# A change to a kernel

A Trainium2 kernel in Tile for eight cores. Each change is traced through the code before it is run; then its result is given, and at the end why.

## The inputs

From the reference program:

~~~python
D_MODEL = 1024
BATCH = 1
SEQ = 1024
DEPTH = 1
CHUNK = 64
HEAD_DIM = 64
RWKV_WIDTH = D_MODEL // 2
RWKV_HEADS = RWKV_WIDTH // HEAD_DIM
SC_WIDTH = D_MODEL // 4
SC_KERNEL = 3
CF_WIDTH = D_MODEL // 4
CF_KERNEL = 31
MIX_WIDTH = RWKV_WIDTH + SC_WIDTH + CF_WIDTH
IN_WIDTH = 3 * RWKV_WIDTH + 3 * SC_WIDTH + 2 * CF_WIDTH
DECAY_RANK = 64
ICLR_RANK = 64
GATE_RANK = 128
FFN_HIDDEN = ((8 * D_MODEL + 3 * 256 - 1) // (3 * 256)) * 256
NORM_EPS = 1e-6
LN_EPS = 1e-5
GN_EPS = 64e-5
kernel_name = "hymba_rwkv7_shortconv_conformer_trunk"
_drawn_inputs = setup_float32
def setup_float32(seed: int = 0) -> dict:
    key = jax.random.key(0)
    ks = iter(jax.random.split(key, 40))
    nrm = lambda shape, s: jax.random.normal(next(ks), shape, jnp.float32) * s
    unif = lambda shape: jax.random.uniform(next(ks), shape, jnp.float32)
    L = DEPTH
    return {
        "x": nrm((BATCH, SEQ, D_MODEL), 1.0),
        "w_in": nrm((L, D_MODEL, IN_WIDTH), D_MODEL ** -0.5),
        "mu_rkv": unif((L, 3 * RWKV_WIDTH)),
        "mu_wag": unif((L, 3, D_MODEL)),
        "w0": nrm((L, RWKV_WIDTH), 0.5),
        "w1": nrm((L, D_MODEL, DECAY_RANK), D_MODEL ** -0.5),
        "w2": nrm((L, DECAY_RANK, RWKV_WIDTH), 0.5 * DECAY_RANK ** -0.5),
        "a0": nrm((L, RWKV_WIDTH), 0.5),
        "a1": nrm((L, D_MODEL, ICLR_RANK), D_MODEL ** -0.5),
        "a2": nrm((L, ICLR_RANK, RWKV_WIDTH), 0.5 * ICLR_RANK ** -0.5),
        "g1": nrm((L, D_MODEL, GATE_RANK), D_MODEL ** -0.5),
        "g2": nrm((L, GATE_RANK, RWKV_WIDTH), GATE_RANK ** -0.5),
        "k_k": 0.85 + nrm((L, RWKV_WIDTH), 0.05),
        "k_a": 1.0 + nrm((L, RWKV_WIDTH), 0.05),
        "r_k": nrm((L, RWKV_HEADS, HEAD_DIM), 0.1),
        "lnx_g": 1.0 + nrm((L, RWKV_WIDTH), 0.05),
        "lnx_b": nrm((L, RWKV_WIDTH), 0.01),
        "sc_conv_w": nrm((L, SC_KERNEL, SC_WIDTH), SC_KERNEL ** -0.5),
        "cf_conv_w": nrm((L, CF_KERNEL, CF_WIDTH), CF_KERNEL ** -0.5),
        "cf_conv_b": nrm((L, CF_WIDTH), 0.01),
        "cf_ln_g": 1.0 + nrm((L, CF_WIDTH), 0.05),
        "cf_ln_b": nrm((L, CF_WIDTH), 0.01),
        "w_o": nrm((L, MIX_WIDTH, D_MODEL), MIX_WIDTH ** -0.5),
        "w_gate": nrm((L, D_MODEL, FFN_HIDDEN), D_MODEL ** -0.5),
        "w_up": nrm((L, D_MODEL, FFN_HIDDEN), D_MODEL ** -0.5),
        "w_down": nrm((L, FFN_HIDDEN, D_MODEL), FFN_HIDDEN ** -0.5),
        "pre_mix_g": 1.0 + nrm((L, D_MODEL), 0.05),
        "post_mix_g": 1.0 + nrm((L, D_MODEL), 0.05),
        "pre_ffn_g": 1.0 + nrm((L, D_MODEL), 0.05),
        "post_ffn_g": 1.0 + nrm((L, D_MODEL), 0.05),
    }
def setup_float32(seed=0):
    import zlib
    import numpy as np
    out = dict(_drawn_inputs(seed))
    spreads = {}
    factors = {'k_k': 64.0,
     'lnx_b': 21.553,
     'cf_conv_b': 7.924,
     'cf_ln_g': 2.705,
     'cf_ln_b': 22.234,
     'w1': 3.142,
     'w2': 3.128,
     'k_a': 3.255,
     'lnx_g': 4.107}
    for name, (base, spread) in spreads.items():
        noise = np.random.default_rng([zlib.crc32(name.encode()), seed]).standard_normal(out[name].shape)
        drawn = base * np.exp(spread * noise) if base else spread * noise
        out[name] = __import__('jax').numpy.asarray(drawn.astype(out[name].dtype))
    for name, factor in factors.items():
        out[name] = (out[name] * factor).astype(out[name].dtype)
    return out
def setup_inputs():
    return {k: jnp.asarray(v).astype(jnp.bfloat16) for k, v in setup_float32(0).items()}
~~~

## The kernel

This version passes the check below. Parts that the changes do not touch are left out, as marked.

~~~python
import numpy as np
import ml_dtypes
from concourse import mybir
from concourse.libnrt import PhysicalAddress, get_dma_mask_from_physical
from concourse.libnrt_rust import logical_to_physical_core_id
import concourse.bass as bass
AF = mybir.ActivationFunctionType
ALU = mybir.AluOpType
BF = mybir.dt.bfloat16
F32 = mybir.dt.float32
AX = mybir.AxisListType
G8 = [list(range(8))]
# ... lines 13 to 26 left out
def const_table():
    s = np.arange(128)[:, None]
    t = np.arange(128)[None, :]
    cols = {}
    cols["idn"] = (s == t)
    lo = (s <= 63).astype(np.float32)
    cols["tin"] = -((s <= t).astype(np.float32) - lo)
    cols["tex"] = -((s < t).astype(np.float32) - lo)
    b16 = (s // 16) == (t // 16)
# ... lines 36 to 44 stand in the diff
    e = np.zeros((128, 64))
    e[np.arange(128), np.arange(128) % 64] = 1
    cols["eye"] = e
    for bs in (16, 32, 64):
        odd = [c for c in range(128) if (c // bs) % 2 == 1]
        m = ((s // bs) % 2 == 0) & ((t // bs) == (s // bs) + 1)
        cols["mz%d" % bs] = m[:, odd]
    cols["hl"] = -np.concatenate([1 - lo, lo], axis=1)
    off, out, o = {}, [], 0
    for k, v in cols.items():
        v = np.broadcast_to(np.asarray(v, dtype=np.float32), (128, np.asarray(v).shape[1]))
        off[k] = (o, o + v.shape[1])
        o += v.shape[1]
        out.append(v)
    return np.concatenate(out, axis=1).astype(ml_dtypes.bfloat16), off
def kernel(tc, ins, outs):
    nc = tc.nc
    V, S, PE, PL, SP = nc.vector, nc.scalar, nc.tensor, nc.gpsimd, nc.sync
    pid = SP.partition_id()
    tab, off = const_table()
# ... lines 65 to 69 left out
    pers = tc.alloc_tile_pool(name="pers", bufs=1)
    rw = tc.alloc_tile_pool(name="rw", bufs=1)
    early = tc.alloc_tile_pool(name="early", bufs=1, side="right")
    conv = tc.alloc_tile_pool(name="conv", bufs=1, side="right")
    ps = tc.alloc_tile_pool(name="ps", bufs=6, space=bass.MemoryType.PSUM)
    ps2 = tc.alloc_tile_pool(name="ps2", bufs=2, space=bass.MemoryType.PSUM)
    def T(pool, shape, dt, name, **k):
        return pool.tile(shape, dt, name=name, **k)
    def bank(name):
        return ps.tile([128, 512], F32, name=name, tag="b")
    def bank2(name):
        return ps2.tile([128, 512], F32, name=name, tag="cp")
    def bankb(name):
        return ps.tile([128, 1024], BF, name=name, tag="b")
    S.preload_act_table_set("natural_log_exp_and_others")
    ct = T(pers, [128, tab.shape[1]], BF, "ct")
    def cst(n):
        a, b = off[n]
        return ct[:, a:b]
# ... lines 89 to 93 left out
    r1 = T(early, [128, 128], BF, "r1")
# ... lines 95 to 101 left out
    PL.dma_start(out=r1[32:40, :], in_=ins["pre_ffn_g"][0].rearrange("(a p) -> a p", p=128))
    PL.dma_start(out=r1[40:46, :], in_=ins["sc_conv_w"][0].rearrange("k (a p) -> (k a) p", p=128))
    PL.dma_start(out=r1[46:108, :], in_=ins["cf_conv_w"][0].rearrange("k (a p) -> (k a) p", p=128))
    PL.dma_start(out=r1[108:110, :], in_=ins["cf_conv_b"][0].rearrange("(a p) -> a p", p=128))
    PL.dma_start(out=r1[110:112, :], in_=ins["cf_ln_g"][0].rearrange("(a p) -> a p", p=128))
    PL.dma_start(out=r1[112:114, :], in_=ins["cf_ln_b"][0].rearrange("(a p) -> a p", p=128))
    xt = []
    for i in range(8):
        t_ = early.tile([128, 1024], BF, name="xt%d" % i)
# ... lines 111 to 117 left out
    wwa = T(early, [128, 8, 128], BF, "wwa")
    SP.dma_start(out=wwa[:, :, 0:64], in_=ins["w1"][0].rearrange("(a p) n -> p a n", p=128))
    SP.dma_start(out=wwa[:, :, 64:128], in_=ins["a1"][0].rearrange("(a p) n -> p a n", p=128))
    wg1 = T(early, [128, 8, 128], BF, "wg1")
# ... lines 122 to 124 left out
        src = ins[n][0] if n == "r_k" else ins[n][0].unsqueeze(0)
        PL.dma_start(out=r2[3 + j:4 + j, 0:64], in_=src)
# ... lines 127 to 138 left out
    wo = T(pers, [128, 8, 1024], BF, "wo")
# ... lines 140 to 142 left out
        l_ = [SP.dma_start(out=wo[:, b, :],
                           in_=ins["w_o"][0][0:512, :].rearrange("(R b p) n -> b R p n", b=4, p=16)[b]) for b in range(4)]
# ... lines 145 to 147 left out
        l_.append(SP.dma_start(out=gpo[:], in_=ins["post_mix_g"][0].partition_broadcast(128)))
        l_.append(SP.dma_start(out=gpf[:], in_=ins["post_ffn_g"][0].partition_broadcast(128)))
# ... lines 150 to 157 left out
        t_ = T(pers, [128, 1], F32, name)
# ... lines 159 to 164 left out
    idn = cst("idn")
    pT = T(pers, [128, 128], F32, "pT")
    pTb = T(pers, [128, 32], BF, "pTb")
    def sigmoid(dst, src, shape, name, bias=0.0, pool=rw, scale=-1.0):
        e_ = T(pool, shape, F32, name + "_e")
        S.activation(out=e_[:], in_=src, func=AF.Exp, scale=scale, bias=bias)
        S.activation(out=e_[:], in_=e_[:], func=AF.Ln, bias=1.0)
        S.activation(out=dst, in_=e_[:], func=AF.Exp, scale=-1.0)
# ... lines 173 to 179 left out
    dg = T(conv, [128, 68, 128], BF, "dg")
# ... lines 181 to 183 left out
    wwa1 = T(early, [128, 8, 128], BF, "wwa1")
    wg11 = T(early, [128, 8, 128], BF, "wg11")
    rkv = [T(rw, [128, 4, 128], BF, n) for n in ("r_eo", "k_eo", "v_eo")]
    gpre = pTb[:, 24:32]
    ET = mybir.EngineType
# ... lines 189 to 191 left out
        S.activation(out=rsx[:, i:i + 2], in_=ssx[:, i:i + 2], func=AF.Ln, scale=1.0 / 1024, bias=eps_rms)
        S.activation(out=rsx[:, i:i + 2], in_=rsx[:, i:i + 2], func=AF.Exp, scale=-0.5)
    def norm_scale(i):
        for k in (i, i + 1):
            V.tensor_scalar(out=xt[k][:], in0=xt[k][:], scalar1=rsx[:, k:k + 1], scalar2=None, op0=ALU.mult)
    def tr_pair(i):
        bs_ = []
        for k in (i, i + 1):
            b_ = bankb("trx%d" % k)
# ... lines 201 to 204 left out
    def evac_pair(bs_):
        for k, b_ in bs_:
            V.tensor_copy(out=hT[:, :, 1 + k * 128:1 + (k + 1) * 128], in_=b_[:].rearrange("p (a t) -> p a t", a=8))
    def proj_mm(q, h):
        b_ = bank("pj%d%d" % (q, h))
        for a in range(8):
            for p in range(2):
                rhs = hT[:, a, h * 512 + p * 128:h * 512 + p * 128 + 512].rearrange("p (c t) -> p c t", t=256)[:, :, 0:129]
                PE.matmul(b_[p * 64:(p + 1) * 64, 0:258].rearrange("p (c t) -> p c t", t=129),
                          lhsT=wrkv[:, a, q * 64:(q + 1) * 64], rhs=rhs, start=(a == 0), stop=(a == 7))
        return b_
    def proj_ev(q, h, b_):
        pm = rw.tile([128, 2, 129], BF, name="pm", tag="pm", bufs=2)
        src = b_[:, 0:258].rearrange("p (c t) -> p c t", t=129)
        S.activation(out=pm[:], in_=src, func=AF.Copy, scale=mu_q[q])
# ... lines 220 to 226 stand in the diff
        S.activation(out=junk[0:32, :], in_=xh[:], func=AF.Square, accum_out=sso[0:32, 1:2])
        S.activation(out=rso[:], in_=sso[:], func=AF.Ln, scale=1.0 / 1024, bias=eps_rms)
        S.activation(out=rso[:], in_=rso[:], func=AF.Exp, scale=-0.5)
        b0 = bankb("pr0")
        PE.transpose(b0[:, 0:32], r1[0:32, :], idn[0:32, 0:32])
        V.tensor_copy(out=pTb[:], in_=b0[:, 0:32])
        V.tensor_tensor(out=rso[0:32, 1:2], in0=rso[0:32, 1:2], in1=flag[:], op=ALU.mult)
        V.tensor_scalar(out=xno[:], in0=xo[:], scalar1=rso[:, 0:1], scalar2=None, op0=ALU.mult)
        V.tensor_scalar(out=xnh[:], in0=xh[:], scalar1=rso[0:32, 1:2], scalar2=None, op0=ALU.mult)
# ... lines 236 to 239 left out
        bh = bankb("trh")
        for a in range(8):
            PE.transpose(bh[:, a * 32:(a + 1) * 32], xnh[:, a * 128:(a + 1) * 128], idn[0:32, 0:32])
        norm_scale(0)
        V.tensor_tensor(out=hTo[:, :, 32:160], in0=bo[:].rearrange("p (a t) -> p a t", a=8),
                        in1=gpre.unsqueeze(2).to_broadcast([128, 8, 128]), op=ALU.mult)
        V.tensor_tensor(out=hTo[:, :, 0:32], in0=bh[:, 0:256].rearrange("p (a t) -> p a t", a=8),
# ... lines 247 to 252 stand in the diff
        t2 = tr_pair(2)
        norm_sq(4)
        PL.tensor_tensor(out=wrkv[:], in0=wrkv[:], in1=PL_scaled, op=ALU.mult)
        norm_scale(4)
# ... lines 257 to 273 stand in the diff
        b_ = bankb("pr2")
        PE.transpose(b_[:, 0:16], r2[:], idn[0:16, 0:16])
        V.tensor_copy(out=p2[:], in_=b_[:, 0:16])
        mu_q = [p2[:, i:i + 1] for i in range(3)]
        a0_, kk_, ka_, rk_, lg_, lb_ = [p2[:, i:i + 1] for i in (4, 5, 6, 7, 8, 9)]
        p3 = T(rw, [128, 8], F32, "p3")
        for i in range(3):
            V.tensor_scalar(out=p3[:, i:i + 1], in0=mu_q[i], scalar1=-1.0, scalar2=1.0, op0=ALU.mult, op1=ALU.add)
        V.tensor_scalar(out=p3[:, 3:4], in0=a0_, scalar1=-1.0, scalar2=None, op0=ALU.mult)
        V.tensor_scalar(out=p3[:, 4:5], in0=kk_, scalar1=-1.0, scalar2=None, op0=ALU.mult)
# ... lines 284 to 289 stand in the diff
        pk0 = proj_mm(1, 0)
        lh = bank("lh")
        for j, (wA, wB) in enumerate(((wwa, wwa1), (wg1, wg11))):
            o_ = lh[:, j * 128:(j + 1) * 128]
            for a in range(8):
                PE.matmul(o_, lhsT=wA[:, a, :], rhs=hTo[:, a, 32:160], start=(a == 0), stop=False)
# ... lines 296 to 302 left out
    V.tensor_scalar(out=lsend[0:64, 0, :], in0=tw[:], scalar1=2.0, scalar2=-1.0, op0=ALU.mult, op1=ALU.add)
    V.tensor_copy(out=lsend[64:128, 0, :], in_=lh[64:128, 0:128])
    sigmoid(lsend[:, 1, :], lh[:, 128:256], [128, 128], "tg", pool=early)
    with tc.collective(replica_groups=G8, shared_outs=[lall[:]], sems=1) as cc:
        (recv,) = cc.sems
        inc = cc.remote_dma_broadcast_einops(lall[:].rearrange("p r j c -> p r (j c)"),
# ... lines 309 to 315 stand in the diff
        after(d_, trig)
    proj_ev(1, 0, pk0)
    for q, h in ((2, 1), (1, 1), (0, 0), (0, 1)):
        proj_ev(q, h, proj_mm(q, h))
    Zfs = {}
    for bs in (16, 32, 64):
        Zfs[bs] = T(rw, [128, 8, 128], BF, "Zf%d" % bs)
        PL.memset(Zfs[bs][:], 0.0)
    r_, k_, v_ = [t_[:].rearrange("p i t -> p (i t)") for t_ in rkv]
    def EO(name, dt=BF):
        t_ = T(rw, [128, 512], dt, name)
        return t_
# ... lines 328 to 333 left out
    S.activation(out=ze[:], in_=zb[:], func=AF.Exp, scale=-1.0)
    S.activation(out=ze[:], in_=ze[:], func=AF.Ln, bias=1.0)
    S.activation(out=sg[:].rearrange("p c j -> p (c j)"), in_=ze[:], func=AF.Exp, scale=-1.0, bias=mhalf)
# ... lines 337 to 342 left out
    for c in range(8):
        p, i = c % 2, c // 2
        o_ = dnp[p * 64:(p + 1) * 64, i:i + 1]
        if c > 0:
            PE.matmul(o_, lhsT=sg[:, c - 1, :], rhs=hl[:, 0:1], start=True, stop=False)
        PE.matmul(o_, lhsT=sg[:, c, :], rhs=hl[:, 1:2], start=(c == 0), stop=True)
    E1, E2, E3 = EO("E1"), EO("E2"), EO("E3")
    S.activation(out=E1[:], in_=cin[:], func=AF.Exp)
    S.activation(out=E2[:], in_=cin[:], func=AF.Exp, scale=-1.0)
    S.activation(out=E3[:], in_=cex[:], func=AF.Exp)
    Dn = T(rw, [128, 4], F32, "Dn")
    S.activation(out=Dn[:], in_=dnp[:, 0:4], func=AF.Exp)
    def lora2(rhs_j, w_, name):
        b2 = bank(name)
# ... lines 357 to 364 left out
    gg = EO("gg")
    S.copy(out=gg[:], in_=gb[:])
    sq = EO("sq")
    S.activation(out=sq[:], in_=k_, func=AF.Square, scale=kk_)
# ... lines 369 to 371 left out
    S.activation(out=ri[:], in_=ssk[:], func=AF.Ln)
    S.activation(out=ri[:], in_=ri[:], func=AF.Exp, scale=-0.5)
    tk = EO("tk")
    V.scalar_tensor_tensor(out=tk[:], in0=ri[:], scalar=1e12, in1=k_, op0=ALU.min, op1=ALU.mult)
    AR = T(rw, [128, 4, 256], BF, "AR")
    def eo3(t_):
        return t_.rearrange("p (i t) -> p i t", i=4)
    V.scalar_tensor_tensor(out=AR[:, :, 0:128], in0=eo3(tk[:]), scalar=nkk, in1=eo3(E3[:]), op0=ALU.mult, op1=ALU.mult)
    aE2 = EO("aE2")
    V.tensor_tensor(out=aE2[:], in0=aa[:], in1=E2[:], op=ALU.mult)
    Bt = EO("Bt")
    V.scalar_tensor_tensor(out=Bt[:], in0=tk[:], scalar=kk_, in1=aE2[:], op0=ALU.mult, op1=ALU.mult)
    k2 = EO("k2")
    V.tensor_scalar(out=k2[:], in0=aa[:], scalar1=ka_, scalar2=omka, op0=ALU.mult, op1=ALU.add)
    V.tensor_tensor(out=k2[:], in0=k2[:], in1=k_, op=ALU.mult)
    Kt = EO("Kt")
    V.tensor_tensor(out=Kt[:], in0=k2[:], in1=E2[:], op=ALU.mult)
    V.tensor_tensor(out=AR[:, :, 128:256], in0=eo3(r_), in1=eo3(E1[:]), op=ALU.mult)
    def to_tok(src3, name):
        b2 = bankb("tt" + name)
        for i in range(4):
            PE.transpose(b2[:, i * 128:(i + 1) * 128], src3[:, i, :], idn)
        return b2
    vt = T(rw, [128, 8, 64], BF, "vt")
    b_ = to_tok(rkv[2][:], "v")
    vsum = T(rw, [128, 8], F32, "vsum")
    b3 = b_[:, 0:512].rearrange("p (c j) -> p c j", j=64)
# ... lines 399 to 459 stand in the diff
            for a in range(8):
                PE.matmul(b2[:, cb_ * 160:(cb_ + 1) * 160], lhsT=wsc[:, a, i * 256 + cb_ * 128:i * 256 + cb_ * 128 + 128],
                          rhs=hTo[:, a, :], start=(a == 0), stop=(a == 7))
# ... lines 463 to 468 left out
    V.tensor_tensor(out=uc[:], in0=val, in1=sgc[:], op=ALU.mult)
    ub = proj(2)
    us = T(conv, [128, 2, 160], BF, "us")
    S.copy(out=us[:], in_=ub)
    gc = proj(1)
    V.tensor_tensor(out=us[:], in0=gc, in1=us[:], op=ALU.mult)
    gbp = proj(0)
    gbs = T(conv, [128, 2, 128], BF, "gbs")
    S.copy(out=gbs[:], in_=gbp[:, :, 32:160])
    scT = T(pers, [128, 2, 128], BF, "scT")
    cfT = T(pers, [128, 2, 128], BF, "cfT")
    b2 = bank2("cvs")
# ... lines 481 to 484 left out
    V.tensor_tensor(out=scT[:], in0=b2[:, 0:256].rearrange("p (c t) -> p c t", c=2), in1=gbs[:], op=ALU.mult)
    b2 = bank2("cvc")
# ... lines 487 to 492 left out
        S.activation(out=cu[:, cb_, :], in_=b2[:, cb_ * 128:(cb_ + 1) * 128], func=AF.Identity, bias=pT[:, 108 + cb_:109 + cb_])
    b2 = bank2("cmean")
# ... lines 495 to 497 left out
    V.tensor_tensor(out=xc[:], in0=cu[:], in1=b2[:, 0:128].unsqueeze(1).to_broadcast([128, 2, 128]), op=ALU.subtract)
    xq = T(conv, [128, 2, 128], BF, "xq")
    S.activation(out=xq[:], in_=xc[:], func=AF.Square)
    b2 = bank2("cvar")
# ... lines 502 to 504 left out
    S.activation(out=rc[:], in_=b2[:, 0:128], func=AF.Ln, bias=eps_ln)
    S.activation(out=rc[:], in_=rc[:], func=AF.Exp, scale=-0.5)
    V.tensor_tensor(out=xc[:], in0=xc[:], in1=rc[:].unsqueeze(1).to_broadcast([128, 2, 128]), op=ALU.mult)
    for cb_ in range(2):
        V.tensor_scalar(out=xc[:, cb_, :], in0=xc[:, cb_, :], scalar1=pT[:, 110 + cb_:111 + cb_],
                        scalar2=pT[:, 112 + cb_:113 + cb_], op0=ALU.mult, op1=ALU.add)
    sl = T(conv, [128, 2, 128], F32, "sl")
    sigmoid(sl[:], xc[:], [128, 2, 128], "sl", pool=conv)
    V.tensor_tensor(out=cfT[:], in0=xc[:], in1=sl[:], op=ALU.mult)
    conv.release()
    early.release()
    gup = tc.alloc_tile_pool(name="gup", bufs=1, side="right", reuse_waits="tile")
    og = [T(gup, [128, 8, 512], BF, "og%d" % n) for n in range(2)]
    wgt, wup = [None] * 6, [None] * 6
    for i in range(5, -1, -1):
        for nm, lst in (("w_up", wup), ("w_gate", wgt)):
            lst[i] = gup.tile([128, 8, HB[i][1] - HB[i][0]], BF, name="%s%d" % (nm, i))
    def load_gu(i):
        a, b = HB[i]
        return [SP.dma_start(out=lst[i][:], in_=ins[nm][0][:, a:b].rearrange("(a p) n -> p a n", p=128))
# ... lines 525 to 550 stand in the diff
            o_ = b2[:, c * 16:(c + 1) * 16]
            PE.matmul(o_, lhsT=l_[:, c, :], rhs=s16 if src is None else src[:, c, :], start=True, stop=(add is None))
# ... lines 553 to 596 stand in the diff
            b3 = bank("du%d%d" % (bs, h))
            for i in range(4):
                c = 4 * h + i
                o_ = b3[:, i * 64:(i + 1) * 64].rearrange("p (b j) -> p b j", j=bs)
                PE.matmul(o_, lhsT=Tm[:, c, :], rhs=Zv[:, c], start=True, stop=False)
                PE.matmul(o_, lhsT=idn, rhs=Uo[:, c, :, 1, :], start=False, stop=True)
            S.copy(out=Uo[:, cs, :, 1, :], in_=b3[:, 0:256].rearrange("p (c b j) -> p c b j", b=nb, j=bs))
        if bs < 64:
            for h in range(2):
                cs = slice(4 * h, 4 * h + 4)
                b4 = bank("dt%d%d" % (bs, h))
                for i in range(4):
                    c = 4 * h + i
# ... lines 610 to 708 stand in the diff
                                             rearrange="R (b p) S c -> S (R p) b c", sizes=dict(b=4, p=16))
        cc.wait_inc(recv, inc, acquire=[mrecv[:]])
        trig = cc.last_trigger.ins.name
    for i in (4, 5):
        for d_ in load_gu(i):
# ... lines 714 to 719 stand in the diff
    for i, (a, b) in enumerate(HB):
        nb = (b - a) // 128
        t_ = late.tile([128, nb, 1024], BF, name="wdn%d" % i)
        d_ = SP.dma_start(out=t_[:], in_=ins["w_down"][0][a:b, :].rearrange("(a p) n -> p a n", p=128))
        after(d_, trig)
        wdn.append(t_)
    def rms_tail(banks, nm):
# ... lines 727 to 751 left out
    for n in range(2):
        b_ = bank("trh2%d" % n)
        for a in range(4):
            PE.matmul(b_[:, a * 128:(a + 1) * 128], lhsT=x1b[:, n, a * 128:(a + 1) * 128], rhs=dgr[:], start=True, stop=True)
        if n == 0:
            V.tensor_tensor(out=h2T[:, 0:4, :], in0=b_[:].rearrange("p (a t) -> p a t", a=4),
                            in1=gpre2[:, 0:4].unsqueeze(2).to_broadcast([128, 4, 128]), op=ALU.mult)
        else:
# ... lines 760 to 765 stand in the diff
        nb = (b - a) // 128
        gbk, ubk = bank("fg%d" % i), bank("fu%d" % i)
        for wt, bk in ((wgt[i], gbk), (wup[i], ubk)):
            for m in range(nb):
                for kb in range(8):
                    PE.matmul(bk[:, m * 128:(m + 1) * 128], lhsT=wt[:, kb, m * 128:(m + 1) * 128], rhs=h2T[:, kb, :],
                              start=(kb == 0), stop=(kb == 7))
        sf = late.tile([128, 512], F32, name="sf", tag="sf", bufs=2)
        S.activation(out=sf[:, 0:nb * 128], in_=gbk[:, 0:nb * 128], func=AF.Silu)
        V.tensor_tensor(out=fT[:, 4 * i:4 * i + nb, :], in0=ubk[:, 0:nb * 128].rearrange("p (m t) -> p m t", t=128),
                        in1=sf[:, 0:nb * 128].rearrange("p (m t) -> p m t", t=128), op=ALU.mult)
        for n in range(2):
# ... lines 778 to 785 stand in the diff
    for n in range(2):
        S.activation(out=fjk[:, n, :], in_=fo[n][:], func=AF.Square, accum_out=fss[:, n:n + 1])
    V.scalar_tensor_tensor(out=frs[:], in0=fss[:, 0:1], scalar=1024e-6, in1=fss[:, 1:2], op0=ALU.add, op1=ALU.add)
# ... lines 789 to 798 stand in the diff
            dst = PhysicalAddress.from_phys(logical_to_physical_core_id(arm.logical - me, arm.node_id_4), node_id=arm.node_id_4)
            if me == 0:
                for n in range(2):
                    tot = 0
                    for r in range(1, 8):
                        src = logical_to_physical_core_id(arm.logical + r, arm.node_id_4)
                        tot += bin(get_dma_mask_from_physical(src, dst.phys)).count("1")
                    cc.wait_entry_barrier(synchronizes=[])
                    cc.wait_inc(cc.sems[n], tot, acquire=[og[n][:]])
            else:
                mask = get_dma_mask_from_physical(arm.pa.phys, dst.phys)
                for n in range(2):
                    cc.remote_dma(og[n][:, me, :], ob[:, n, :], remote_sem=cc.sems[n], pid=dst.pnc, routing_id=dst.rid,
# ... lines 812 to 817 left out
~~~

## The check

Each version is built for the chip and then run in the instruction-level simulator with its race detector on. The run must end, and the outputs must be finite and agree with the reference within bounds. A version can fail by a data race, a semaphore race, a deadlock, NaN or inf, wrong values, a read of memory that it has not written, or a refusal by the build. The simulator fills memory that was never written with NaN and refuses most reads of bytes that still belong to an earlier tile. Tile gives a tile its slot at its first write; tiles of one tag take their slots in the order in which the code first writes them, while other ready work may be reordered; a deadlock over slots is found when the kernel is built.

## Change 1, to the kernel above

~~~diff
--- before.py
+++ after.py
@@ -36,9 +36,9 @@
     cols["e16"] = (s < t) & b16
     cols["d16"] = (s > t) & b16
     cols["su"] = s < t
+    cols["iu"] = s <= t
     cols["b16"] = b16
     cols["s16"] = ((s % 16) == t)[:, 0:16]
-    cols["iu"] = s <= t
     cols["blk"] = (s // 64) == (t // 64)
     cols["one"] = np.ones((128, 128))
     cols["mean"] = np.full((128, 128), 1.0 / 256)
@@ -220,7 +220,7 @@
         V.scalar_tensor_tensor(out=rkv[q][:, 2 * h:2 * h + 2, :], in0=src[:, :, 1:129], scalar=omu[q],
                                in1=pm[:, :, 0:128], op0=ALU.mult, op1=ALU.add)
     PL_scaled = gpre.unsqueeze(2).to_broadcast([128, 8, 192])
-    with tc.manual_schedule(engines={ET.PE, ET.DVE}):
+    with tc.manual_schedule(engines={ET.PE, ET.DVE, ET.Activation}):
         V.memset(sso[:], 1.0)
         V.memset(hT[:, :, 0:1], 0.0)
         S.activation(out=junk[:], in_=xo[:], func=AF.Square, accum_out=sso[:, 0:1])
@@ -247,6 +247,9 @@
                         in1=gpre.unsqueeze(2).to_broadcast([128, 8, 32]), op=ALU.mult)
         norm_sq(2)
         t0 = tr_pair(0)
+        b1 = bankb("pr1")
+        PE.transpose(b1[:, 0:128], r1[:], idn)
+        V.tensor_copy(out=pT[:], in_=b1[:, 0:128])
         PL.tensor_tensor(out=dhT[:], in0=hTo[:, :, 31:159], in1=hTo[:, :, 32:160], op=ALU.subtract)
         norm_scale(2)
         evac_pair(t0)
@@ -257,17 +260,6 @@
         evac_pair(t2)
         t4 = tr_pair(4)
         norm_sq(6)
-        evac_pair(t4[0:1])
-        for q, (w_, o_) in enumerate(((wwa[:, :, 0:64], wwa1[:, :, 0:64]), (wwa[:, :, 64:128], wwa1[:, :, 64:128]),
-                                      (wg1[:], wg11[:]))):
-            n = 128 if q == 2 else 64
-            mu = pTb[:, q * 8:(q + 1) * 8].unsqueeze(2).to_broadcast([128, 8, n])
-            (PL if q == 2 else V).tensor_tensor(out=o_, in0=w_, in1=mu, op=ALU.mult)
-        norm_scale(6)
-        evac_pair(t4[1:2])
-        b1 = bankb("pr1")
-        PE.transpose(b1[:, 0:128], r1[:], idn)
-        V.tensor_copy(out=pT[:], in_=b1[:, 0:128])
         V.tensor_copy(out=r2[:, 64:128], in_=r2[:, 0:64])
         msend = T(rw, [64, 8, 128], BF, "msend")
         p2 = T(rw, [128, 16], F32, "p2")
@@ -284,6 +276,14 @@
         V.tensor_scalar(out=p3[:, 5:6], in0=ka_, scalar1=-1.0, scalar2=1.0, op0=ALU.mult, op1=ALU.add)
         omu = [p3[:, i:i + 1] for i in range(3)]
         na0, nkk, omka = p3[:, 3:4], p3[:, 4:5], p3[:, 5:6]
+        evac_pair(t4[0:1])
+        for q, (w_, o_) in enumerate(((wwa[:, :, 0:64], wwa1[:, :, 0:64]), (wwa[:, :, 64:128], wwa1[:, :, 64:128]),
+                                      (wg1[:], wg11[:]))):
+            n = 128 if q == 2 else 64
+            mu = pTb[:, q * 8:(q + 1) * 8].unsqueeze(2).to_broadcast([128, 8, n])
+            (PL if q == 2 else V).tensor_tensor(out=o_, in0=w_, in1=mu, op=ALU.mult)
+        norm_scale(6)
+        evac_pair(t4[1:2])
         pv0 = proj_mm(2, 0)
         t6 = tr_pair(6)
         evac_pair(t6)
@@ -309,7 +309,7 @@
                                              lsend[:].rearrange("p j c -> p (j c)"),
                                              remote_sem=recv, repeat="R p c -> S p R c")
         cc.wait_inc(recv, inc, acquire=[lall[:]])
-        trig = cc.last_trigger.ins.name
+        trig = trig_l = cc.last_trigger.ins.name
     def after(d_, name):
         tc.add_manual_dep(d_.ins, name, mybir.DependencyInfo(mybir.DependencyClass.Sync, mybir.DependencyReason.DATA))
     for d_ in [load_wsc(i) for i in (2, 1, 0)] + load_wo():
@@ -399,61 +399,11 @@
     V.tensor_reduce(out=vsum[:], in_=b3, axis=AX.X, op=ALU.add)
     V.tensor_scalar(out=vsum[:], in0=vsum[:], scalar1=1.0 / 64, scalar2=None, op0=ALU.mult)
     V.tensor_tensor(out=vt[:], in0=b3, in1=vsum[:].unsqueeze(2).to_broadcast([128, 8, 64]), op=ALU.subtract)
-    Lm = T(rw, [128, 8, 128], BF, "Lm")
-    D1 = T(rw, [128, 8, 128], BF, "D1")
-    E1m = T(rw, [128, 8, 128], BF, "E1m")
-    ArbT = T(rw, [128, 8, 128], BF, "ArbT")
-    AakT = T(rw, [128, 8, 128], BF, "AakT")
-    ArkT = T(rw, [128, 8, 128], BF, "ArkT")
-    def par4(t_, p, i0=0, i1=4):
-        return t_[:].rearrange("p (i q) t -> p q i t", q=2)[:, p, i0:i1]
-    def cb(n, k):
-        a = cst(n)
-        return a.unsqueeze(1).to_broadcast([128, k, a.shape[1]])
-    for p in range(2):
-        rows = slice(p * 64, (p + 1) * 64)
-        b2 = bank("g3%d" % p)
-        for i in range(4):
-            PE.matmul(b2[:, i * 128:(i + 1) * 128], lhsT=AR[rows, i, 0:128], rhs=eo3(Bt[:])[rows, i, :], start=True, stop=True)
-        b23 = b2[:].rearrange("p (i t) -> p i t", i=4)
-        S.copy(out=par4(Lm, p), in_=b23)
-        V.tensor_tensor(out=par4(D1, p), in0=b23, in1=cb("d16", 4), op=ALU.mult)
-    for p in range(2):
-        rows = slice(p * 64, (p + 1) * 64)
-        for h in range(2):
-            b2 = bank("g1%d%d" % (p, h))
-            for i in range(2):
-                PE.matmul(b2[:, i * 256:(i + 1) * 256], lhsT=eo3(Bt[:])[rows, 2 * h + i, :], rhs=AR[rows, 2 * h + i, :], start=True, stop=True)
-            b23 = b2[:].rearrange("p (i t) -> p i t", i=2)
-            V.tensor_tensor(out=par4(E1m, p, 2 * h, 2 * h + 2), in0=b23[:, :, 0:128], in1=cb("e16", 2), op=ALU.mult)
-            o_ = par4(ArbT, p, 2 * h, 2 * h + 2)
-            S.copy(out=o_, in_=b23[:, :, 128:256])
-            PL.tensor_tensor(out=o_, in0=o_, in1=cb("iu", 2), op=ALU.mult)
-    def fill_g2(p, h):
-        rows = slice(p * 64, (p + 1) * 64)
-        b2 = bank("g2%d%d" % (p, h))
-        for i in range(2):
-            PE.matmul(b2[:, i * 256:(i + 1) * 256], lhsT=eo3(Kt[:])[rows, 2 * h + i, :], rhs=AR[rows, 2 * h + i, :], start=True, stop=True)
-        b23 = b2[:].rearrange("p (i t) -> p i t", i=2)
-        o_ = par4(AakT, p, 2 * h, 2 * h + 2)
-        o2 = par4(ArkT, p, 2 * h, 2 * h + 2)
-        S.copy(out=o_, in_=b23[:, :, 0:128])
-        V.tensor_copy(out=o2, in_=b23[:, :, 128:256])
-        PL.tensor_tensor(out=o_, in0=o_, in1=cb("su", 2), op=ALU.mult)
-        PL.tensor_tensor(out=o2, in0=o2, in1=cb("iu", 2), op=ALU.mult)
-    Rt = T(rw, [128, 8, 128], BF, "Rt")
-    Btok = T(rw, [128, 8, 64], BF, "Btok")
-    Ktok = T(rw, [128, 8, 64], BF, "Ktok")
-    def fill_tok(src, dst, name):
-        b_ = to_tok(src, name)
-        V.tensor_copy(out=dst, in_=b_[:, 0:512].rearrange("p (c j) -> p c j", j=64))
-    def fill_akv():
-        b_ = bank("akv")
-        for c in range(8):
-            PE.matmul(b_[:, c * 64:(c + 1) * 64], lhsT=AakT[:, c, :], rhs=vt[:, c, :], start=True, stop=True)
-        S.copy(out=Rt[:, :, 64:128], in_=b_[:].rearrange("p (c j) -> p c j", j=64))
     for j in range(68):
-        (PL if j % 3 == 0 else V).tensor_scalar(out=dg[:, j, :], in0=idn, scalar1=pT[:, 40 + j:41 + j], scalar2=1.0, op0=ALU.mult, op1=ALU.mult)
+        on_pool = j % 3 == 0
+        d_ = (PL if on_pool else V).tensor_scalar(out=dg[:, j, :], in0=idn, scalar1=pT[:, 40 + j:41 + j], scalar2=1.0, op0=ALU.mult, op1=ALU.mult)
+        if on_pool:
+            tc.add_manual_dep(d_.ins, trig_l, mybir.DependencyInfo(mybir.DependencyClass.NoSync, mybir.DependencyReason.DATA))
     def proj(i):
         b2 = bank2("sc%d" % i)
         for cb_ in range(2):
@@ -525,26 +475,49 @@
                 for nm, lst in (("w_gate", wgt), ("w_up", wup))]
     for i in range(4):
         load_gu(i)
-    U2 = T(rw, [128, 8, 128], BF, "U2")
+    Lm = T(rw, [128, 8, 128], BF, "Lm")
+    D1 = T(rw, [128, 8, 128], BF, "D1")
+    E1m = T(rw, [128, 8, 128], BF, "E1m")
+    ArbT = T(rw, [128, 8, 128], BF, "ArbT")
+    AKT = T(rw, [128, 8, 2, 128], BF, "AKT")
+    Rt = T(rw, [128, 8, 128], BF, "Rt")
+    Btok = T(rw, [128, 8, 64], BF, "Btok")
+    Ktok = T(rw, [128, 8, 64], BF, "Ktok")
+    U = T(rw, [128, 8, 128], BF, "U")
     Tm = T(rw, [128, 8, 128], BF, "Tm")
     D2 = T(rw, [128, 8, 128], BF, "D2")
     E2m = T(rw, [128, 8, 128], BF, "E2m")
-    def level(dst, prods, nm, add=None):
+    D4 = D1
+    Ucs = [T(rw, [128, 8, 16], BF, "Uc%d" % i) for i in range(5)]
+    W = T(rw, [128, 8, 128], BF, "W")
+    MT = T(rw, [128, 4, 64], BF, "MT")
+    ND = T(rw, [128, 4, 64], F32, "ND")
+    RW = T(rw, [128, 4, 128], BF, "RW")
+    rk2, BG, G2 = EO("rk2"), EO("BG"), EO("G2")
+    q = T(rw, [128, 4, 64], BF, "q")
+    mrecv = T(pers, [128, 4, 128], BF, "mrecv")
+    ssy = T(rw, [128, 8], F32, "ssy")
+    rsy = T(rw, [128, 8], F32, "rsy")
+    ysq = T(rw, [128, 512], BF, "ysq")
+    yn = T(rw, [128, 512], BF, "yn")
+    ym = T(rw, [128, 512], BF, "ym")
+    s16 = cst("s16")
+    b16 = cst("b16").rearrange("p (b j) -> p b j", j=16).unsqueeze(1)
+    suiu = ct[:, off["su"][0]:off["iu"][1]]
+    def par4(t_, p, i0=0, i1=4):
+        return t_.rearrange("p (i q) t -> p q i t", q=2)[:, p, i0:i1]
+    def cb(n, k):
+        a = cst(n)
+        return a.unsqueeze(1).to_broadcast([128, k, a.shape[1]])
+    def level(dst, prods, nm):
         for h in range(2):
             b2 = bank(nm + str(h))
             for i in range(4):
                 c = 4 * h + i
-                o_ = b2[:, i * 128:(i + 1) * 128]
-                PE.matmul(o_, lhsT=prods[0][:, c, :], rhs=prods[1][:, c, :], start=True, stop=(add is None))
-                if add is not None:
-                    l_, r__ = add(c)
-                    PE.matmul(o_, lhsT=l_, rhs=r__, start=False, stop=True)
+                PE.matmul(b2[:, i * 128:(i + 1) * 128], lhsT=prods[0][:, c, :], rhs=prods[1][:, c, :], start=True, stop=True)
             src = b2[:].rearrange("p (i t) -> p i t", i=4)
             V.tensor_copy(out=dst[:, 4 * h:4 * h + 2, :], in_=src[:, 0:2])
             S.copy(out=dst[:, 4 * h + 2:4 * h + 4, :], in_=src[:, 2:4])
-    D4 = D1
-    Ucs = [T(rw, [128, 8, 16], BF, "Uc%d" % i) for i in range(5)]
-    s16 = cst("s16")
     def clevel(dst, l_, src, nm, add):
         b2 = bank(nm)
         for c in range(8):
@@ -553,44 +526,88 @@
             if add is not None:
                 PE.matmul(o_, lhsT=idn, rhs=s16 if add is True else add[:, c, :], start=False, stop=True)
         S.copy(out=dst[:], in_=b2[:, 0:128].rearrange("p (c j) -> p c j", j=16))
+    def fill_g2(p, h):
+        rows = slice(p * 64, (p + 1) * 64)
+        b2 = bank("g2%d%d" % (p, h))
+        for i in range(2):
+            PE.matmul(b2[:, i * 256:(i + 1) * 256], lhsT=eo3(Kt[:])[rows, 2 * h + i, :], rhs=AR[rows, 2 * h + i, :], start=True, stop=True)
+        o_ = par4(AKT[:].rearrange("p c k t -> p c (k t)"), p, 2 * h, 2 * h + 2)
+        S.copy(out=o_, in_=b2[:].rearrange("p (i t) -> p i t", i=2))
+        PL.tensor_tensor(out=o_, in0=o_, in1=suiu.unsqueeze(1).to_broadcast([128, 2, 256]), op=ALU.mult)
+    def fill_tok(src, dst, name):
+        b_ = to_tok(src, name)
+        V.tensor_copy(out=dst, in_=b_[:, 0:512].rearrange("p (c j) -> p c j", j=64))
+    mixp = [bank2("mix0"), bank2("mix1")]
+    def mix_part(j0, n):
+        for j in range(j0, j0 + 4):
+            kb = (4, 5, 6, 7, 0, 1, 2, 3)[j]
+            lhs = scT[:, kb - 4, :] if kb in (4, 5) else cfT[:, kb - 6, :] if kb in (6, 7) else mrecv[:, kb, :]
+            PE.matmul(mixp[n][:], lhsT=lhs, rhs=wo[:, kb, n * 512:(n + 1) * 512], start=(j == 0), stop=(j == 7))
+    def warm(n, name):
+        wb = bank(name)
+        for _ in range(n):
+            PE.matmul(wb[:], lhsT=idn, rhs=ct[:, 0:512], start=True, stop=True)
+    man = tc.manual_schedule(engines={ET.PE, ET.DVE, ET.Activation})
+    man.__enter__()
+    for p in (1, 0):
+        rows = slice(p * 64, (p + 1) * 64)
+        b2 = bank("g3%d" % p)
+        for i in range(4):
+            PE.matmul(b2[:, i * 128:(i + 1) * 128], lhsT=AR[rows, i, 0:128], rhs=eo3(Bt[:])[rows, i, :], start=True, stop=True)
+        b23 = b2[:].rearrange("p (i t) -> p i t", i=4)
+        S.copy(out=par4(Lm[:], p), in_=b23)
+        if p == 0:
+            V.tensor_tensor(out=par4(D1[:], p), in0=b23, in1=cb("d16", 4), op=ALU.mult)
+        else:
+            PL.tensor_tensor(out=par4(D1[:], p), in0=par4(Lm[:], p), in1=cb("d16", 4), op=ALU.mult)
+    for p in range(2):
+        rows = slice(p * 64, (p + 1) * 64)
+        for h in range(2):
+            b2 = bank("g1%d%d" % (p, h))
+            for i in range(2):
+                PE.matmul(b2[:, i * 256:(i + 1) * 256], lhsT=eo3(Bt[:])[rows, 2 * h + i, :], rhs=AR[rows, 2 * h + i, :], start=True, stop=True)
+            b23 = b2[:].rearrange("p (i t) -> p i t", i=2)
+            V.tensor_tensor(out=par4(E1m[:], p, 2 * h, 2 * h + 2), in0=b23[:, :, 0:128], in1=cb("e16", 2), op=ALU.mult)
+            o_ = par4(ArbT[:], p, 2 * h, 2 * h + 2)
+            S.copy(out=o_, in_=b23[:, :, 128:256])
+            PL.tensor_tensor(out=o_, in0=o_, in1=cb("iu", 2), op=ALU.mult)
+    V.scalar_tensor_tensor(out=rk2[:], in0=r_, scalar=rk_, in1=k2[:], op0=ALU.mult, op1=ALU.mult)
     level(D2, (E1m, D1), "d2")
     level(E2m, (D1, E1m), "e2")
     clevel(Ucs[0], D1, None, "uc1", True)
+    bon = bank("bon")
+    PE.matmul(bon[:], lhsT=cst("blk"), rhs=rk2[:], start=True, stop=True)
     level(D4, (E2m, D2), "d4")
     clevel(Ucs[1], D2, Ucs[0], "uc2", Ucs[0])
-    fill_g2(0, 0)
+    V.tensor_tensor(out=BG[:], in0=bon[:], in1=v_, op=ALU.mult)
+    V.scalar_tensor_tensor(out=BG[:], in0=BG[:], scalar=lb_, in1=gg[:], op0=ALU.add, op1=ALU.mult)
+    V.tensor_scalar(out=G2[:], in0=gg[:], scalar1=lg_, scalar2=None, op0=ALU.mult)
     clevel(Ucs[2], D4, Ucs[1], "uc4", Ucs[1])
     clevel(Ucs[3], D4, Ucs[2], "uc5", None)
-    fill_g2(0, 1)
     clevel(Ucs[4], D4, Ucs[3], "uc8", Ucs[2])
-    U = U2
-    b16 = cst("b16").rearrange("p (b j) -> p b j", j=16).unsqueeze(1)
     for h in range(4):
         cs = slice(2 * h, 2 * h + 2)
         (PL if h == 3 else V).tensor_tensor(out=U[:, cs].rearrange("p c (b j) -> p c b j", j=16), in1=b16.to_broadcast([128, 2, 8, 16]),
                                             in0=Ucs[4][:, cs].unsqueeze(2).to_broadcast([128, 2, 8, 16]), op=ALU.mult)
-    b2 = bankb("t8")
-    for c in range(8):
-        PE.transpose(b2[:, c * 128:(c + 1) * 128], U[:, c, :], idn)
-    src = b2[:].rearrange("p (c t) -> p c t", c=8)
-    S.copy(out=Tm[:, 0:4], in_=src[:, 0:4])
-    S.copy(out=Tm[:, 4:8], in_=src[:, 4:8])
-    fill_g2(1, 0)
-    fill_g2(1, 1)
-    fill_tok(AR[:, :, 0:128], Rt[:, :, 0:64], "a")
+    fill_g2(0, 0)
+    b8 = [bankb("t8%d" % h) for h in range(2)]
+    for h in range(2):
+        for i in range(4):
+            PE.transpose(b8[h][:, i * 128:(i + 1) * 128], U[:, 4 * h + i, :], idn)
+        S.copy(out=Tm[:, 4 * h:4 * h + 4], in_=b8[h][:, 0:512].rearrange("p (c t) -> p c t", c=4))
     for bs in (16, 32, 64):
         nb = 64 // bs
         Zf = Zfs[bs]
         Zv = Zf[:].rearrange("p c (b q j) -> p c b q j", q=2, j=bs)[:, :, :, 1, :]
         Uo = U[:].rearrange("p c (b q j) -> p c b q j", q=2, j=bs)
         To = Tm[:].rearrange("p c (b q j) -> p c b q j", q=2, j=bs)
+        mz = cst("mz%d" % bs).rearrange("p (b j) -> p b j", j=bs).unsqueeze(1).to_broadcast([128, 4, nb, bs])
         for h in range(2):
             cs = slice(4 * h, 4 * h + 4)
             b2 = bank("z%d%d" % (bs, h))
             for i in range(4):
                 PE.matmul(b2[:, i * 64:(i + 1) * 64].rearrange("p (b j) -> p b j", j=bs), lhsT=Lm[:, 4 * h + i, :],
                           rhs=Uo[:, 4 * h + i, :, 1, :], start=True, stop=True)
-            mz = cst("mz%d" % bs).rearrange("p (b j) -> p b j", j=bs).unsqueeze(1).to_broadcast([128, 4, nb, bs])
             V.tensor_tensor(out=Zv[:, cs], in0=b2[:, 0:256].rearrange("p (c b j) -> p c b j", b=nb, j=bs), in1=mz, op=ALU.mult)
         for h in range(2):
             cs = slice(4 * h, 4 * h + 4)
@@ -610,99 +627,110 @@
                     o_ = b4[:, i * 64:(i + 1) * 64].rearrange("p (b j) -> p b j", j=bs)
                     PE.matmul(o_, lhsT=Zf[:, c, :], rhs=To[:, c, :, 0, :], start=True, stop=False)
                     PE.matmul(o_, lhsT=idn, rhs=To[:, c, :, 0, :], start=False, stop=True)
-                S.copy(out=To[:, cs, :, 0, :], in_=b4[:, 0:256].rearrange("p (c b j) -> p c b j", b=nb, j=bs))
+                V.tensor_copy(out=To[:, cs, :, 0, :], in_=b4[:, 0:256].rearrange("p (c b j) -> p c b j", b=nb, j=bs))
         if bs == 16:
+            fill_g2(0, 1)
+            fill_g2(1, 0)
             fill_tok(eo3(Bt[:]), Btok[:], "b")
-            fill_akv()
         if bs == 32:
+            fill_g2(1, 1)
+            fill_tok(AR[:, :, 0:128], Rt[:, :, 0:64], "a")
             fill_tok(eo3(Kt[:]), Ktok[:], "k")
-    rk2 = EO("rk2")
-    V.scalar_tensor_tensor(out=rk2[:], in0=r_, scalar=rk_, in1=k2[:], op0=ALU.mult, op1=ALU.mult)
-    bon = bank("bon")
-    PE.matmul(bon[:], lhsT=cst("blk"), rhs=rk2[:], start=True, stop=True)
-    BG = EO("BG")
-    V.tensor_tensor(out=BG[:], in0=bon[:], in1=v_, op=ALU.mult)
-    V.scalar_tensor_tensor(out=BG[:], in0=BG[:], scalar=lb_, in1=gg[:], op0=ALU.add, op1=ALU.mult)
-    G2 = EO("G2")
-    V.tensor_scalar(out=G2[:], in0=gg[:], scalar1=lg_, scalar2=None, op0=ALU.mult)
-    W = T(rw, [128, 8, 128], BF, "W")
+    b_ = bank("akv")
+    for c in range(8):
+        PE.matmul(b_[:, c * 64:(c + 1) * 64], lhsT=AKT[:, c, 0, :], rhs=vt[:, c, :], start=True, stop=True)
+    V.tensor_copy(out=Rt[:, :, 64:128], in_=b_[:].rearrange("p (c j) -> p c j", j=64))
     level(W, (U, Rt), "w")
     mtb, nbk, rwb = bank("mtb"), bank("nbk"), bank("rwb")
     for c in range(8):
         p, i = c % 2, c // 2
         PE.matmul(mtb[p * 64:(p + 1) * 64, i * 64:(i + 1) * 64], lhsT=W[:, c, 0:64], rhs=Btok[:, c, :], start=True, stop=True)
-    for c in range(7):
-        p, i = (c + 1) % 2, (c + 1) // 2
-        o_ = nbk[p * 64:(p + 1) * 64, i * 64:(i + 1) * 64]
-        PE.matmul(o_, lhsT=Btok[:, c, :], rhs=W[:, c, 64:128], start=True, stop=False)
-        PE.matmul(o_, lhsT=Ktok[:, c, :], rhs=vt[:, c, :], start=False, stop=True)
+        if c < 7:
+            p, i = (c + 1) % 2, (c + 1) // 2
+            o_ = nbk[p * 64:(p + 1) * 64, i * 64:(i + 1) * 64]
+            PE.matmul(o_, lhsT=Btok[:, c, :], rhs=W[:, c, 64:128], start=True, stop=False)
+            PE.matmul(o_, lhsT=Ktok[:, c, :], rhs=vt[:, c, :], start=False, stop=True)
     for c in range(8):
         p, i = c % 2, c // 2
         PE.matmul(rwb[p * 64:(p + 1) * 64, i * 128:(i + 1) * 128], lhsT=W[:, c, 0:64], rhs=ArbT[:, c, :], start=True, stop=True)
-    MT = T(rw, [128, 4, 64], BF, "MT")
-    V.tensor_tensor(out=MT[:], in0=mtb[:, 0:256].rearrange("p (i j) -> p i j", j=64), in1=cb("eye", 4), op=ALU.add)
-    ND = T(rw, [128, 4, 64], F32, "ND")
     nb3 = nbk[:, 0:256].rearrange("p (i j) -> p i j", j=64)
     V.tensor_tensor(out=ND[64:128], in0=nb3[64:128], in1=Dn[64:128].unsqueeze(2).to_broadcast([64, 4, 64]), op=ALU.mult)
+    V.tensor_copy(out=q[64:128, 0, :], in_=ND[64:128, 0, :])
+    V.tensor_tensor(out=MT[:], in0=mtb[:, 0:256].rearrange("p (i j) -> p i j", j=64), in1=cb("eye", 4), op=ALU.add)
     V.tensor_tensor(out=ND[0:64, 1:4], in0=nb3[0:64, 1:4], in1=Dn[0:64, 1:4].unsqueeze(2).to_broadcast([64, 3, 64]), op=ALU.mult)
-    RW = T(rw, [128, 4, 128], BF, "RW")
-    mixp = [bank2("mix0"), bank2("mix1")]
-    def mix_part(j0, n):
-        for j in range(j0, j0 + 4):
-            kb = (4, 5, 6, 7, 0, 1, 2, 3)[j]
-            lhs = scT[:, kb - 4, :] if kb in (4, 5) else cfT[:, kb - 6, :] if kb in (6, 7) else mrecv[:, kb, :]
-            PE.matmul(mixp[n][:], lhsT=lhs, rhs=wo[:, kb, n * 512:(n + 1) * 512], start=(j == 0), stop=(j == 7))
-    mix_part(0, 0)
-    mix_part(0, 1)
-    q = T(rw, [128, 4, 64], BF, "q")
-    mrecv = T(pers, [128, 4, 128], BF, "mrecv")
-    ssy = T(rw, [128, 8], F32, "ssy")
-    rsy = T(rw, [128, 8], F32, "rsy")
-    ysq = T(rw, [128, 512], BF, "ysq")
-    yn = T(rw, [128, 512], BF, "yn")
-    ym = T(rw, [128, 512], BF, "ym")
-    V.tensor_copy(out=q[64:128, 0, :], in_=ND[64:128, 0, :])
-    for h in range(2):
-        V.tensor_tensor(out=RW[:, 2 * h:2 * h + 2], in0=rwb[:].rearrange("p (i t) -> p i t", i=4)[:, 2 * h:2 * h + 2],
-                        in1=AR[:, 2 * h:2 * h + 2, 128:256], op=ALU.add)
-    for h in range(2):
-        ybs = [bank("yb%d%d" % (h, p)) for p in range(2)]
-        for i in (2 * h, 2 * h + 1):
-            for p in range(2):
-                c = 2 * i + p
-                rows = slice(p * 64, (p + 1) * 64)
-                if 0 < c < 7:
-                    cp = bank("cp")
-                    np_, ni = (c + 1) % 2, (c + 1) // 2
-                    nrows = slice(np_ * 64, (np_ + 1) * 64)
-                    PE.matmul(cp[nrows, 0:64], lhsT=MT[rows, i, :], rhs=q[rows, i, :], start=True, stop=True)
-                    V.scalar_tensor_tensor(out=q[nrows, ni, :], in0=cp[nrows, 0:64], scalar=Dn[nrows, ni:ni + 1],
-                                           in1=ND[nrows, ni, :], op0=ALU.mult, op1=ALU.add)
-                o_ = ybs[p][:, (i % 2) * 64:(i % 2) * 64 + 64]
-                PE.matmul(o_, lhsT=ArbT[:, c, :], rhs=W[:, c, 64:128], start=True, stop=False)
-                PE.matmul(o_, lhsT=ArkT[:, c, :], rhs=vt[:, c, :], start=False, stop=(c == 0))
-                if c > 0:
-                    PE.matmul(o_, lhsT=RW[rows, i, :], rhs=q[rows, i, :], start=False, stop=True)
-        hs = slice(256 * h, 256 * h + 256)
+    def step(c):
+        p, i = c % 2, c // 2
+        rows = slice(p * 64, (p + 1) * 64)
+        cp = bank("cp")
+        np_, ni = (c + 1) % 2, (c + 1) // 2
+        nrows = slice(np_ * 64, (np_ + 1) * 64)
+        PE.matmul(cp[nrows, 0:64], lhsT=MT[rows, i, :], rhs=q[rows, i, :], start=True, stop=True)
+        V.scalar_tensor_tensor(out=q[nrows, ni, :], in0=cp[nrows, 0:64], scalar=Dn[nrows, ni:ni + 1],
+                               in1=ND[nrows, ni, :], op0=ALU.mult, op1=ALU.add)
+    def y_mm(c, ybs):
+        p, i = c % 2, c // 2
+        rows = slice(p * 64, (p + 1) * 64)
+        o_ = ybs[p][:, (i % 2) * 64:(i % 2) * 64 + 64]
+        PE.matmul(o_, lhsT=ArbT[:, c, :], rhs=W[:, c, 64:128], start=True, stop=False)
+        PE.matmul(o_, lhsT=AKT[:, c, 1, :], rhs=vt[:, c, :], start=False, stop=(c == 0))
+        if c > 0:
+            PE.matmul(o_, lhsT=RW[rows, i, :], rhs=q[rows, i, :], start=False, stop=True)
+    def half(t_, h, p):
+        return t_[:, 256 * h:256 * h + 256].rearrange("p (i q j) -> p q i j", q=2, j=64)[:, p]
+    def post1(h, ybs):
+        for p in range(2):
+            S.activation(out=half(ysq, h, p), in_=ybs[p][:, 0:128].rearrange("p (i j) -> p i j", j=64), func=AF.Square)
+    def post2(h):
         ss4, rs4 = ssy[:, 4 * h:4 * h + 4], rsy[:, 4 * h:4 * h + 4]
-        for p in range(2):
-            S.activation(out=ysq[:, hs].rearrange("p (i q j) -> p q i j", q=2, j=64)[:, p],
-                         in_=ybs[p][:, 0:128].rearrange("p (i j) -> p i j", j=64), func=AF.Square)
-        V.tensor_reduce(out=ss4, in_=ysq[:, hs].rearrange("p (c j) -> p c j", j=64), axis=AX.X, op=ALU.add)
+        V.tensor_reduce(out=ss4, in_=ysq[:, 256 * h:256 * h + 256].rearrange("p (c j) -> p c j", j=64), axis=AX.X, op=ALU.add)
         S.activation(out=rs4, in_=ss4, func=AF.Ln, scale=1.0 / 64, bias=eps_gn)
         S.activation(out=rs4, in_=rs4, func=AF.Exp, scale=-0.5)
+    def post3(h, ybs):
+        rs4 = rsy[:, 4 * h:4 * h + 4]
         for p in range(2):
-            V.tensor_tensor(out=yn[:, hs].rearrange("p (i q j) -> p q i j", q=2, j=64)[:, p],
-                            in0=ybs[p][:, 0:128].rearrange("p (i j) -> p i j", j=64),
+            V.tensor_tensor(out=half(yn, h, p), in0=ybs[p][:, 0:128].rearrange("p (i j) -> p i j", j=64),
                             in1=rs4.rearrange("p (i q) -> p q i", q=2)[:, p].unsqueeze(2).to_broadcast([128, 2, 64]), op=ALU.mult)
         b2 = bankb("yT%d" % h)
         for i in range(2):
             PE.transpose(b2[:, i * 128:(i + 1) * 128], yn[:, 256 * h + i * 128:256 * h + (i + 1) * 128], idn)
+        return b2
+    def post4(h, b2):
+        hs = slice(256 * h, 256 * h + 256)
         V.tensor_tensor(out=ym[:, hs], in0=b2[:, 0:256], in1=G2[:, hs], op=ALU.mult)
         for p in range(2):
             rows = slice(p * 64, (p + 1) * 64)
             o_ = msend[:].rearrange("p (i q) t -> p q i t", q=2)[:, p, 2 * h:2 * h + 2, :]
             V.tensor_tensor(out=o_, in0=eo3(ym[:])[rows, 2 * h:2 * h + 2, :], in1=eo3(BG[:])[rows, 2 * h:2 * h + 2, :], op=ALU.add)
+    yb0 = [bank("yb0%d" % p) for p in range(2)]
+    step(1)
+    for h in range(2):
+        V.tensor_tensor(out=RW[:, 2 * h:2 * h + 2], in0=rwb[:].rearrange("p (i t) -> p i t", i=4)[:, 2 * h:2 * h + 2],
+                        in1=AR[:, 2 * h:2 * h + 2, 128:256], op=ALU.add)
+    y_mm(0, yb0)
+    step(2)
+    y_mm(1, yb0)
+    step(3)
+    y_mm(2, yb0)
+    step(4)
+    y_mm(3, yb0)
+    post1(0, yb0)
+    step(5)
+    yb1 = [bank("yb1%d" % p) for p in range(2)]
+    y_mm(4, yb1)
+    step(6)
+    y_mm(5, yb1)
+    post2(0)
+    y_mm(6, yb1)
+    y_mm(7, yb1)
+    post1(1, yb1)
+    t0 = post3(0, yb0)
+    post2(1)
+    post4(0, t0)
+    mix_part(0, 0)
+    mix_part(0, 1)
+    t1 = post3(1, yb1)
+    post4(1, t1)
+    warm(5, "wm0")
     with tc.collective(replica_groups=G8, shared_outs=[mrecv[:]], sems=1) as cc:
         (recv,) = cc.sems
         inc = cc.remote_dma_broadcast_einops(mrecv[:], msend[:], remote_sem=recv,
@@ -714,6 +742,7 @@
             after(d_, trig)
     mix_part(4, 0)
     mix_part(4, 1)
+    warm(12, "wm1")
     rw.release()
     late = tc.alloc_tile_pool(name="late", bufs=1, reuse_waits="tile")
     wdn = []
@@ -760,6 +789,7 @@
             for a in range(4):
                 S.activation(out=h2T[:, 4 + a, :], in_=b_[:, a * 128:(a + 1) * 128], func=AF.Copy, scale=gpre2[:, 4 + a:5 + a])
     V.tensor_scalar(out=gpf[:], in0=gpf[:], scalar1=32.0, scalar2=None, op0=ALU.mult)
+    man.__exit__(None, None, None)
     fT = T(late, [128, 22, 128], BF, "fT")
     fo = [ps2.tile([128, 512], F32, name="fo%d" % n, tag="cp") for n in range(2)]
     for i, (a, b) in enumerate(HB):
@@ -778,8 +808,6 @@
             for m in range(nb):
                 kk = 4 * i + m
                 PE.matmul(fo[n][:], lhsT=fT[:, kk, :], rhs=wdn[i][:, m, n * 512:(n + 1) * 512], start=(kk == 0), stop=(kk == 21))
-    for n in range(2):
-        PL.memset(og[n][:], 0.0)
     fss = T(late, [128, 2], F32, "fss")
     frs = T(late, [128, 1], F32, "frs")
     fjk = T(late, [128, 2, 512], BF, "fjk")
@@ -789,10 +817,13 @@
     PL.tensor_tensor(out=frs[:], in0=frs[:], in1=mhalf, op=ALU.pow)
     rs = frs
     ob = T(late, [128, 2, 512], BF, "ob")
+    man = tc.manual_schedule(engines={ET.DVE})
+    man.__enter__()
     for n in range(2):
         V.scalar_tensor_tensor(out=tmf[:, n, :], in0=fo[n][:], scalar=rs[:, 0:1], in1=gpf[:, n * 512:(n + 1) * 512],
                                op0=ALU.mult, op1=ALU.mult)
         V.tensor_tensor(out=ob[:, n, :], in0=tmf[:, n, :], in1=x1[:, n, :], op=ALU.add)
+    man.__exit__(None, None, None)
     with tc.collective(replica_groups=G8, shared_outs=[og[0][:], og[1][:]], sems=2) as cc:
         for arm in tc.SwitchCoreId([mybir.EngineType.Pool], n=128):
             me = arm.logical % 8
~~~

### Trace

1. Hunks in order.
 - Table: `iu` moves next to `su`.
 - First manual region: Activation is added; `pr1`, `pr2` and `p3` work moves ahead of the wag products.
 - `trig_l` is kept, and each Pool-made `dg` column gets a NoSync edge on it.
 - The scan setup moves after the conv branch. `AakT` and `ArkT` become `AKT`, and `U2` becomes `U`.
 - A second manual region on PE, DVE and Activation opens, with `D1` split between DVE and Pool.
 - `Tm`, `akv` and `dt` evacuations change; `step`, `y_mm` and `post1` to `post4` replace the nested loop; two `warm` runs appear.
 - The region closes after `gpf`; `PL.memset(og[n][:], 0.0)` goes; a DVE-only region wraps the tail.

2. Table. `suiu = ct[:, off["su"][0]:off["iu"][1]]` must hold exactly 256 columns. Insertion order is now `su`, `iu`, `b16`, so it spans 128 + 128. Total width and the named offsets stay consistent, since `off` is computed from the same dictionary.

3. First region. Does anything read `pT`, `mu_q` or `p3` before its write? `b1` is filled by the transpose of `r1`, then copied to `pT`; `p2` follows the `pr2` transpose, then `mu_q` and `p3`, all before `proj_ev`. The wag products read `pTb`, copied from `b0` far earlier. `norm_sq(6)` still precedes `norm_scale(6)`, which precedes `tr_pair(6)`.
 Tag `b` has six slots. At `pr1` the live banks are the two of `t0` plus `b1`, three. At `pr2` they are the two of `t4` plus one. The printed order leaves room.

4. The NoSync edge. Could the trigger need `dg`? The lora trigger sends `lsend`, built from `lh` and `tw`, and is traced earlier; `dg` depends on `idn` and `pT`. The edge runs forward only. It carries no data dependency, so its lack of a semaphore exposes no bytes.

5. `AKT`. Is the fused mask right? Trip p=0, h=0: two products of 256 columns fill 512 fp32, one bank. `o_` is `[128, 2, 256]`, chunks 0 and 2. Columns 0:128 come from the A half of `AR` and get `su`; 128:256 come from the R half and get `iu`. `akv` reads `AKT[:, c, 0, :]`, and `y_mm` reads `AKT[:, c, 1, :]`, matching the old pair. Pool works on SBUF only, as the Trainium skill's PSUM page requires. Calls are (0,0) after `U`, (0,1) and (1,0) at bs=16, and (1,1) at bs=32; all eight chunks precede `akv`. Size: 8·2·128·2 = 4096 bytes, equal to two old tiles of 2048.

6. `D1`. For p=1, Pool reads `Lm`, just copied from the bank by ACT, and masks it with 0 or 1. Both routes round the same fp32 value to bf16. `level(D2, ...)` then reads `D1` through tracked tile dependencies. `D4 = D1` is rewritten only by `d4`, after `d2`, `e2` and `uc1` have read it in code order.

7. Block inversion. The two `t8` banks each take four transposes into columns 0:512 of a 1024-wide bf16 bank, and each half of `Tm` is copied. `mz` does not depend on h, so hoisting it changes nothing. `Rt[:, :, 0:64]` is filled at bs=32 and 64:128 by `akv`, before `level(W, (U, Rt), "w")`. `Btok` and `Ktok` are both filled before `mtb` and `nbk`.

8. Accumulation. In `nbk` each pair opens with `start=True` and closes with `stop=True` before the next pair in that bank; the interleaved `mtb` matmuls use another bank. `y_mm` issues its three matmuls consecutively. The skill's PSUM page warns that a second open group in one bank × quadrant loses partial sums; none is open here.

9. Recurrence by hand. `q[64:128, 0]` holds state 1, copied from `ND` after its multiply. `step(1)` reads rows 64:128, i=0, and writes rows 0:64, ni=1: state 2. `step(4)` reads rows 0:64, i=2, and writes rows 64:128, ni=2: state 5. `step(6)` writes rows 64:128, ni=3: state 7. `y_mm(1)` uses state 1 and `y_mm(7)` state 7; `y_mm(0)` stops without `q`. Both halves of `RW` precede `y_mm(0)`. `MT` precedes `step(1)`. The undefined `q[0:64, 0]` is never read.

10. Can fixed order deadlock on PSUM slots? After `MT` and `ND`, only `rwb` survives. `step(1)` adds one `cp`: two banks. Then `rwb` retires, and the `yb0` pair gets slots at `y_mm(0)` and `y_mm(1)`, after `cp`'s first write. Around `step(6)` the `yb0` pair, the first `yb1` bank and a `cp` are live: four. At `post3(0)` both pairs make four; `yT0` is first written after the last reads of the `yb0` pair, and `post4(0)` frees `yT0`. `yT1` is first written after the last reads of the two `yb1` banks. `wm0` is never read and can retire after its five matmuls. `mix0` and `mix1` use tag `cp` of `ps2`; the conv branch's banks there are all consumed earlier in code order. Six slots suffice, and every printed dependency points forward.

11. Tail of the scan. `ssy` halves, `rsy` halves, `yn` and `ym` are each written before use: `post1(0)`, `post2(0)`, `post3(0)`, `post4(0)`, and likewise for 1. `mix_part(0, n)` reads `scT`, `cfT` and `wo` only; `mix_part(4, n)` comes after the wait that acquires `mrecv`. `warm` reads `idn` and `ct[:, 0:512]`, loaded table columns, with N=512 in one bank. `mixp` groups stay open across `warm`, but that writes a separate bank.

12. The removed memset. Is `og` still owned and written before a read? The tile lies in `gup`, which is over released `conv` and `early` space, and its former first write disappears. The collective now claims it through `shared_outs=[og[0][:], og[1][:]]`, the form `mrecv` uses without any printed memset. `cc.wait_entry_barrier` stands on core 0's path, and senders 1 to 7 fill `og[n][:, me, :]` before `cc.wait_inc(cc.sems[n], tot, acquire=[og[n][:]])` finishes. Index 0, and `og` on the other cores, have no printed writer now. A reader of those bytes would stand in the left-out last lines; none is printed. On the printed evidence the slices sent are covered and no faulty read is shown.

13. Output region. `rs`, `fo`, `gpf` and `x1` precede the DVE operations, and each DVE instruction has at most one PSUM tensor, `fo[n]`. The two halves of `ob` are distinct.

14. Weighing. Arithmetic, masks, recurrence and slots close on printed lines. The riskiest new access is `og` without its memset: remote slices are closed by the `wait_inc` acquiring `og[n][:]`, with residual doubt over slice 0 and the non-root cores. The forecast is a pass, with an uninitialised read of `og` as the main alternative.

Verdict before the run: it passes the check (chance of passing: 66 in 100).

### Result

The version read memory that it had not written, or went out of bounds.

~~~text
concourse.bass_interp.WorkerFailure: Worker process crashed during simulation: 2 (exit code 1), 3 (exit code 1), 4 (exit code 1), 6 (exit code 1)
Worker 2 raised RuntimeError: Attempt to read data for sbuf tensor og0_935 (id: 101) accessed memory that's potentially conflicting with
- wsc_180 (line 77, id: 27)
(The other workers' errors are in this exception's `raised`, and on stderr.)
~~~

## Trying a fix

The message names workers 2, 3, 4 and 6; its read is worker 2's, of `og0_935`, over bytes of `wsc_180`; the other workers' errors are not printed. Tile `og0` lies on the right side, over the released `conv`. The change removed `PL.memset(og[n][:], 0.0)`, the only printed write covering a whole `og` tile on every core. `shared_outs` writes nothing, and senders 1 to 7 reach only slices 1 to 7 of core 0. On worker 2 no write therefore separates `wsc` from a read of `og0`, which likely stands in the left-out last lines. Step 12 saw the missing writers but dismissed them. Each core needs a full local write of both tiles before the collective; the former place gives it. `mrecv` needs none: every core receives all of it.

~~~diff
--- before.py
+++ after.py
@@ -809,4 +809,6 @@
                 kk = 4 * i + m
                 PE.matmul(fo[n][:], lhsT=fT[:, kk, :], rhs=wdn[i][:, m, n * 512:(n + 1) * 512], start=(kk == 0), stop=(kk == 21))
+    for n in range(2):
+        PL.memset(og[n][:], 0.0)
     fss = T(late, [128, 2], F32, "fss")
     frs = T(late, [128, 1], F32, "frs")
~~~

Both `og` tiles are now written in full on all eight cores before the collective, so a later read meets zeros or received slices, and the first write takes over the bytes of `wsc`. No space is added, and Pool lies outside both manual engine sets. The passing kernel had the same order of memset and collective. What remains is a race or wrong values elsewhere in the rewritten scan that the crash hid; a pass is likely. Chance of passing: 88 in 100.

The patched version passed the check.

The run confirms that restoring both memsets ends the refused read, and nothing else failed; the patched version was not run on a chip. It cures the fault and gives up the removal of the memsets. "Each core needs a full local write" is too strong: core 0's slices 1 to 7 are written remotely, so filling the rest is another, untested, mend. The place of the read was guessed at left-out lines.

## Why change 1 failed

The rule, given with the check, is that a tile gets its slot at its first write and most reads of bytes that still belong to an earlier tile are refused. Before the change the memset was that write on every core. `cc.wait_inc(..., acquire=[og[n][:]])` stands in core 0's arm and makes later accesses wait for a count: it writes nothing, and on the other cores no remote write into `og` stands behind that count. On a chip, stale `wsc` bytes would be read; whether they reach an output is not settled by the printed lines.

The trace in hindsight. Step 12 went wrong. It saw that "Index 0, and `og` on the other cores, have no printed writer now", then closed with "no faulty read is shown". Two things were assumed: that `shared_outs=[og[0][:], og[1][:]]` claims the bytes, and that `mrecv` is a fair comparison. `mrecv` is in `pers`, which is not laid over a released pool, and its broadcast fills all eight cores' copies. `og` has no such broadcast.

The printed code gave a sign of this beforehand: the deleted memset filled slice 0 and seven cores' copies, which the collective does not cover. Such a fill points to a reader on every core, though none is printed.

Step 14 named this read as the main alternative but ranked it below a pass.

Step 10 also says the `yb0` pair takes slots after `rwb` retires. `y_mm(0)` does not read `RW`, and the first matmul of `y_mm(1)` does not either, so nothing printed makes the pair wait for that; with `rwb` still live the count stays within six. The patched version keeps that order and was built without a deadlock.

To carry over. When a change deletes a fill of a collective's landing tile, list for every core and slice who still writes it before it is read; a `wait_inc` with `acquire=` writes nothing on any core.
